# A change to a kernel

A Trainium2 kernel in Tile. Each change is traced through the code before it is run; then its result is given, and at the end why.

## The inputs

From the reference program:

~~~python
D_MODEL = 1024
BATCH = 1
SEQ = 256
DEPTH = 2
GRID_W = 64
CTX_LEN = 256
HEAD_DIM = 64
D_MIX = D_MODEL
D_RWKV = D_MIX // 2
D_CONV = D_MIX // 4
D_FOURIER = D_MIX - D_RWKV - D_CONV
N_RWKV_HEADS = D_RWKV // HEAD_DIM
N_CONV_GROUPS = D_CONV // HEAD_DIM
N_FOURIER_GROUPS = D_FOURIER // HEAD_DIM
D_DECAY_LORA = 64
D_AAA_LORA = 64
D_GATE_LORA = 128
D_FF = 2816
N_EXPERTS = 8
TOP_K = 2
D_FF_EXPERT = 3584
N_DENSE = (DEPTH + 1) // 2
N_MOE = DEPTH // 2
NORM_EPS = 1e-6
GN_EPS = 64e-5
POS_BASE = 10000.0
COL_SIZES = (D_RWKV, D_RWKV, D_DECAY_LORA, D_DECAY_LORA, D_AAA_LORA, D_AAA_LORA, D_RWKV, D_GATE_LORA,
             D_CONV, D_CONV, D_CONV, D_FOURIER)
D_STATE_COLS = 2 * D_RWKV + 2 * D_DECAY_LORA + 2 * D_AAA_LORA
D_IN = 4 * D_RWKV // 2 * 1 + D_RWKV + 2 * D_DECAY_LORA + 2 * D_AAA_LORA + D_GATE_LORA + 3 * D_CONV + D_FOURIER
kernel_name = "hybrid_rwkv7_shortconv_fourier_moe_dit"
_first_inputs = setup_inputs
_narrow_inputs = setup_inputs
~~~

The reference program's inputs, by name, type and shape:

~~~text
x: float32 [1, 256, 1024]
c: float32 [1, 1024]
ctx: float32 [1, 256, 1024]
c_ctx: float32 [1024]
ada_w: float32 [2, 1024, 6144]
ada_b: float32 [2, 6144]
norm_g: float32 [2, 4, 1024]
w_in: float32 [2, 1024, 2944]
w_out: float32 [2, 1024, 1024]
rwkv_mu: float32 [2, 2, 3, 512]
rwkv_mu_w: float32 [2, 2, 64]
rwkv_mu_a: float32 [2, 2, 64]
rwkv_w0: float32 [2, 2, 512]
rwkv_w2: float32 [2, 2, 64, 512]
rwkv_a0: float32 [2, 2, 512]
rwkv_a2: float32 [2, 2, 64, 512]
rwkv_g2: float32 [2, 128, 512]
rwkv_k_k: float32 [2, 512]
rwkv_k_a: float32 [2, 512]
rwkv_r_k: float32 [2, 8, 64]
rwkv_gn_w: float32 [2, 512]
rwkv_gn_b: float32 [2, 512]
conv_w: float32 [2, 3, 256]
ffn_w_gate: float32 [1, 1024, 2816]
ffn_w_up: float32 [1, 1024, 2816]
ffn_w_down: float32 [1, 2816, 1024]
router_w: float32 [1, 1024, 8]
router_b: float32 [1, 8]
moe_w_gate: float32 [1, 8, 1024, 3584]
moe_w_up: float32 [1, 8, 1024, 3584]
moe_w_down: float32 [1, 8, 3584, 1024]
~~~

## The kernel

This version passes the check below. Parts that the changes do not touch are left out, as marked.

~~~python
import math
from contextlib import ExitStack
import numpy as np
import concourse.bass as bass
import concourse.tile as tile
from concourse import mybir
F32 = mybir.dt.float32
F32R = mybir.dt.float32r
I32 = mybir.dt.int32
AF = mybir.ActivationFunctionType
OP = mybir.AluOpType
AX = mybir.AxisListType
PSUM = bass.MemoryType.PSUM
D = 1024
# ... lines 15 to 21 left out
EPS = 1e-6
# ... lines 23 to 32 left out
    blk = (p[:, None] // 64 == p[None] // 64).astype(f)
# ... lines 34 to 40 left out
    rs = np.zeros((128, 2, 128), f)
# ... lines 42 to 68 left out
class K:
    def __init__(self, nc, tc, A, out, dbg=None, stop=None):
        self.nc, self.tc, self.A, self.out = nc, tc, A, out
        self.dbg = dbg or {}
# ... lines 73 to 78 stand in the diff
    def pool(self, name, side="left", bufs=1):
        return self.tc.tile_pool(name=name, bufs=bufs, side=side, reuse_waits="tile")
    def ps(self, name="ps", tag="ch"):
        return self.psum.tile([128, 512], F32, name=self.nm(name), tag=tag, bufs={"ps": 1, "ch": 2, "sc": 2, "iv": 2, "fl": 1}[tag])
    def T(self, pool, shape, tag, dt=F32, bufs=None):
        return pool.tile(shape, dt, name=self.nm(tag), tag=tag, bufs=bufs)
    def split(self, hi, lo, src):
        self.nc.scalar.activation(hi, src, AF.Copy)
        self.nc.vector.tensor_tensor(lo, src, hi.bitcast(F32), op=OP.subtract)
    def mm3(self, ps, lh, ll, rh, rl, first, last):
        mm = self.nc.tensor.matmul
        mm(ps, lhsT=lh, rhs=rh, start=first, stop=False)
        mm(ps, lhsT=lh, rhs=rl, start=False, stop=False)
        mm(ps, lhsT=ll, rhs=rh, start=False, stop=last)
    def mm(self, ps, l, r, start=True, stop=True):
        self.nc.tensor.matmul(ps, lhsT=l, rhs=r, start=start, stop=stop)
    def tr(self, ps, src, n=128):
        self.nc.tensor.transpose(ps, src, self.ident[0:n, 0:n])
    def dump(self, name, ap):
        if name in self.dbg:
            self.nc.sync.dma_start(self.dbg[name], ap)
    def go(self):
        with ExitStack() as st:
            self.st = st
            self.const = st.enter_context(self.pool("const"))
            self.dram = st.enter_context(self.tc.tile_pool(name="dram", bufs=1, space=bass.MemoryType.DRAM))
# ... lines 105 to 122 stand in the diff
        self.c = c
        self.ident = c["ident"]
        self.ada = self.const.tile([128, 8, 32], F32, name="ada")
        nc.gpsimd.memset(self.ada, 0.0)
        with self.pool("cond", "right") as tmp:
# ... lines 128 to 130 left out
            cs = self.T(tmp, [16, 128], "cs")
            nc.scalar.activation(cs, cv, AF.Silu)
            p = self.ps()
# ... lines 134 to 140 stand in the diff
            nc.sync.dma_start(xs[1][:, t], A["x"][0, 128 * t:128 * t + 128])
        pos = self.T(tmp, [128, 2, D], "pos")
        nc.scalar.dma_start(pos, A["c_pos"].rearrange("(t p) d -> p t d", p=128))
        nc.vector.tensor_tensor(xs[1], xs[1], pos, op=OP.add)
    def params(self, l):
        nc, A = self.nc, self.A
        pr = self.const.tile([68, 128], F32, name=f"pr{l}", tag="pr")
# ... lines 148 to 167 left out
        H = self.const.tile([128, 68], F32, name=f"H{l}", tag="H")
        nc.vector.tensor_scalar(H, P, 0.5, None, op0=OP.mult)
        G = self.const.tile([128, 68], F32, name=f"G{l}", tag="G")
# ... lines 171 to 186 stand in the diff
            self.ksum = lp.tile([128, 4, 2], F32, name=f"ksum{l}", tag="ksum")
            for p in range(4):
                nc.vector.tensor_scalar(self.rones[:, p], blk, P[:, 48 + p:49 + p], None, op0=OP.mult)
                nc.vector.tensor_scalar(self.ksum[:, p], self.c["half"], P[:, 40 + p:41 + p], P[:, 40 + p:41 + p], op0=OP.mult, op1=OP.mult)
            hb = lp.tile([40, 512], F32, name=f"hb{l}", tag="hb")
# ... lines 192 to 197 left out
    def adaln(self, l, g, pool, nb=None, keep=False):
        nc, A = self.nc, self.A
        p = self.ps("ada", "fl")
        def rows(tag, fill, one):
# ... lines 202 to 206 left out
        def bias():
# ... lines 208 to 215 left out
        if keep:
            br, ng = bias(), rows("ng", 1.0, weight)
        for k in range(8):
            w = self.T(pool, [128, 2048], "wa" if keep else ("hi", "lo")[k % 2], bufs=nb if keep else None)
            nc.sync.dma_start(w, A["ada_w"][l, 128 * k:128 * k + 128, 2048 * g:2048 * g + 2048])
            for j in range(4):
                self.mm(p[32 * j:32 * j + 32], self.ada[:, k, :], w[:, 512 * j:512 * j + 512], k == 0, k == 7)
            yield
        if not keep:
            br = bias()
        out = self.T(pool, [128, 512], "ao") if keep else br
        nc.vector.tensor_tensor(out, p, br, op=OP.add)
        if keep:
            nc.vector.tensor_tensor(out, out, ng, op=OP.mult)
            self.ar0 = out
        else:
            nc.gpsimd.tensor_tensor(out, out, rows("u", 1.0, weight), op=OP.mult)
            nc.gpsimd.dma_start(self.ard[l, g], out)
    def mods(self, pool, l, g):
# ... lines 235 to 244 stand in the diff
        nc.vector.tensor_copy(t, v[:, j0:j0 + 2, :, 0:2])
        return t.rearrange("p h m s -> p (h m) s")
    def row_bcast(self, pool, tag, ar, j0, s):
        nc = self.nc
        t = self.T(pool, [128, D], tag)
        for h in range(2):
            j = j0 + h
            p = self.ps()
            self.mm(p, self.c["rows"][32 * j:32 * j + 32, 128 * s:128 * s + 128], ar[32 * j:32 * j + 32])
            nc.scalar.activation(t[:, 512 * h:512 * h + 512], p, AF.Copy)
        return t
    def rstd(self, pool, ss, n, eps, tag):
        nc = self.nc
        t = self.T(pool, list(ss.shape), tag)
        nc.vector.tensor_scalar(t, ss, 1.0 / n, eps, op0=OP.mult, op1=OP.add)
        nc.scalar.activation(t, t, AF.Sqrt)
        nc.vector.reciprocal(t, t)
        return t
    def norm_x(self, pool, xs, tts, in_place=False):
        nc = self.nc
        ss = self.T(pool, [128, 4], "ss")
        for t in tts:
            junk = self.T(pool, [128, D], "junk")
            nc.scalar.activation(junk, xs[t // 2][:, t % 2], AF.Square, accum_out=ss[:, t:t + 1])
        r = self.rstd(pool, ss[:, tts[0]:tts[-1] + 1], D, EPS, "rs")
        xn = None if in_place else self.T(pool, [128, 4, D], "xn")
        for i, t in enumerate(tts):
            x = xs[t // 2][:, t % 2]
            nc.vector.tensor_scalar(x if in_place else xn[:, t], x, r[:, i:i + 1], None, op0=OP.mult)
        return xn
    def x_T(self, pool, xs, fill):
        self.norm_x(pool, xs, [0, 1, 2, 3], True)
        xT = self.T(pool, [128, 8, 512], "xT")
        for k in range(8):
            p = self.ps("xT")
            for t in range(4):
                self.tr(p[:, 128 * t:128 * t + 128], xs[t // 2][:, t % 2, 128 * k:128 * k + 128])
            if k % 2:
                self.nc.scalar.activation(xT[:, k], p, AF.Copy)
            else:
# ... lines 285 to 390 stand in the diff
            w = self.T(pool, [128, 8, 128], "wf", bufs=nf)
            nc.sync.dma_start(w, A["w_in"][l, :, 128 * m:128 * m + 128].rearrange("(k p) n -> p k n", p=128))
            p = self.ps("z", tags[i % len(tags)])
            for k0 in range(0, 8, nk):
                wh = self.T(pool, [128, nk, 128], "wh", F32R, nw)
                wl = self.T(pool, [128, nk, 128], "wl", F32R, nw)
                self.split(wh, wl, w[:, k0:k0 + nk])
                for k in range(nk):
                    self.mm3(p[:, 0:256], wh[:, k], wl[:, k], hi[:, k0 + k], lo[:, k0 + k], k0 + k == 0, k0 + k == 7)
# ... lines 400 to 408 stand in the diff
        dft = self.T(pool, [128, 2, 2, 256], "wf", bufs=2)
        for i in range(2):
            nc.sync.dma_start(dft[:, i], A["c_dft256"][i].rearrange("(k p) n -> p k n", p=128))
        f = self.T(pool, [128, 2, 256], "u", bufs=2)
        nc.sync.dma_start(f, zd[21:23, :, s, 1:257].rearrange("m p n -> p m n"))
        gs = []
        for tt in range(2):
            p = self.ps("f1", "fl")
# ... lines 417 to 421 left out
        p = self.ps("f2", "fl")
# ... lines 423 to 431 left out
        rows, n = (1, 256) if s == 0 else (4, 64)
        for b in range(2):
# ... lines 434 to 444 left out
            V.scalar_tensor_tensor(y[:, :, 0:n - 1], hv[:, :, 1:n], w(2), y[:, :, 0:n - 1], op0=OP.mult, op1=OP.add)
            GP.tensor_tensor(g[:, 1], h[:, 1], g[:, 0], op=OP.mult)
            nc.gpsimd.dma_start(yd[:, s, b], g[:, 1])
        g = self.T(pool, [128, 256], "u", bufs=2)
        nc.sync.dma_start(g, zd[14, :, s, 1:257])
# ... lines 450 to 491 stand in the diff
        return ap if d == 0 else ap[..., ::-1]
    def window(self, s, g, d, m, n, tag, pt=slice(0, 128), bufs=2):
        t0 = self.region(g, d).start
        w = self.T(self.pre, [128, n, 130], tag, bufs=bufs)
        self.nc.sync.dma_start(w[pt], self.zd[m:m + n, pt, s, t0:t0 + 130].rearrange("m p n -> p m n"))
        return w
    def lerp(self, out, w, i, d, pt=slice(0, 128)):
        tmp = self.T(self.pre, [128, 128], "ltmp", bufs=2)
# ... lines 500 to 502 left out
    def keys(self, s, g):
        nc, pre = self.nc, self.pre
# ... lines 505 to 517 left out
        ss = self.T(pre, [128, 16], "kss")
# ... lines 519 to 526 left out
        p = self.ps("rt", tag)
# ... lines 528 to 536 left out
    def prelim(self, s, g, d, want):
        nc, pre = self.nc, self.pre
        P, H, G = self.P, self.H, self.G
        V, GP = nc.vector, nc.gpsimd
# ... lines 541 to 549 left out
        sg = self.tmp()
        ag = self.tmp()
        for (wt, xt, dst, b0) in ((self.w2, tw, sg, 24), (self.a2, ta, ag, 32)):
            pp = self.ps("lora", "ps")
            for p in range(4):
                self.mm(pp[:, 128 * p:128 * p + 128], wt[half, 128 * p:128 * p + 128], xt[half])
                nc.scalar.activation(dst[:, p], pp[:, 128 * p:128 * p + 128], AF.Tanh, scale=0.5,
# ... lines 557 to 565 stand in the diff
        nc.scalar.activation(di, cum, AF.Exp, scale=KAPPA)
        dc = self.T(pre, [128, 4, 2], "dc", bufs=6)
        V.tensor_copy(dc.rearrange("p a b -> p (a b)"), dx[:, :, 64])
        k = self.xk[d]
        kn = self.tmp()
        V.tensor_tensor(kn, k, self.head_bcast(self.kri[d], self.hb[0], "ps"), op=OP.mult)
        ar = self.T(pre, [128, 4, 2, 2, 64], "ar", bufs=4)
# ... lines 573 to 578 left out
        V.scalar_tensor_tensor(t1, v8(ag), 1.0, di, op0=OP.add, op1=OP.mult)
# ... lines 580 to 588 left out
        if want:
# ... lines 590 to 603 left out
            else:
                tb = self.tmp()
# ... lines 606 to 614 stand in the diff
                o = prep[d]
                for h in range(2):
                    p_ = self.ps("A", "iv")
                    hp = slice(64 * h, 64 * h + 64)
                    for p in range(4):
                        self.mm(p_[:, 128 * p:128 * p + n], o["bk"][hp, p, c].rearrange("p a b -> p (a b)"),
                                o["ar"][hp, p, c].rearrange("p a b -> p (a b)")[:, 0:n])
                    pv = p_.rearrange("p (a b) -> p a b", a=4)[:, :, 0:n]
# ... lines 623 to 644 stand in the diff
                nc.scalar.activation(bt.rearrange("p a b -> p (a b)"), p_, AF.Copy)
                r2 = self.T(rw, [128, 256], "R2", bufs=2)
                p_ = self.ps("R2", "sc")
                for p in range(4):
                    for h in range(2):
                        self.mm(p_[64 * h:64 * h + 64, 64 * p:64 * p + 64], AT[64:128, c, d, h, p, 0:64], uv[64:128, p, 64 * h:64 * h + 64])
                nc.scalar.activation(r2, p_[:, 0:256], AF.Copy)
                UV.append(uv), BT.append(bt), R2.append(r2)
            Sn = self.T(rw, [128, 2, 4, 64], "S", bufs=2)
            for d in range(2):
# ... lines 655 to 661 stand in the diff
                        for h in range(2):
                            hp = slice(64 * h, 64 * h + 64)
                            self.mm(p_[hp, 64 * p:64 * p + 64], ar[hp, p, c, 0], Sd[hp, p])
                for h in range(2):
                    hp = slice(64 * h, 64 * h + 64)
# ... lines 667 to 677 left out
                for p in range(4):
                    for h in range(2):
                        hp = slice(64 * h, 64 * h + 64)
# ... lines 681 to 699 left out
            self.Sst = Sn
        if want:
            self.readout(s, g, Y)
    def readout(self, s, g, Y):
        nc, pre = self.nc, self.pre
# ... lines 705 to 711 stand in the diff
                self.mm(pn[:, c:c + 2], sq[:, p], self.c["half"])
        ss = self.T(pre, [128, 16], "yss")
        V.tensor_scalar(ss, pn[:, 0:16], 1.0 / HD, GN_EPS, op0=OP.mult, op1=OP.add)
# ... lines 715 to 721 stand in the diff
    def inverse(self, AT):
        nc, rw = self.nc, self.rw
        V = nc.vector
        NU = 32
        ATu = AT.rearrange("p c d h q n -> p (c d h q) n")
# ... lines 727 to 738 left out
        tmp = self.T(rw, [64, 256], "itmp", bufs=1)
# ... lines 740 to 770 left out
        for r in range(4):
            o, i_ = ATu[0:32, r::4, 32:64], p[32 * r:32 * r + 32, 0:256].rearrange("p (a b) -> p a b", b=32)
            if r % 2:
# ... lines 774 to 805 stand in the diff
            for i in range(2):
                q = 2 * p2 + i
                pv = p[:, 256 * i:256 * i + 256]
                self.mm(pv, g2[:, 128 * q:128 * q + 128], sg)
# ... lines 810 to 815 stand in the diff
            for k2 in range(4):
                w = self.T(pool, [128, 2, 512], "wf", bufs=nf)
                nc.sync.dma_start(w, A["w_out"][l, (512 + 256 * k2) % D:(512 + 256 * k2) % D + 256, ns].rearrange("(k p) n -> p k n", p=128))
                for i in range(2):
                    k = (4 + 2 * k2 + i) % 8
                    wh = self.T(pool, [128, 512], "wh", F32R, 2)
                    wl = self.T(pool, [128, 512], "wl", F32R, 2)
                    self.split(wh, wl, w[:, i])
# ... lines 824 to 898 stand in the diff
        b = src.unsqueeze(3).to_broadcast([128, n, 8, 8])
        gt = self.T(pool, [128, n, 8, 8], "gt")
        eq = self.T(pool, [128, n, 8, 8], "eq")
        V.tensor_tensor(gt, a, b, op=OP.is_gt)
        V.tensor_tensor(eq, a, b, op=OP.is_equal)
# ... lines 904 to 906 left out
        V.tensor_tensor(gt, gt, eq, op=OP.add)
        r = self.T(pool, [128, n, 8], "rank")
        V.tensor_reduce(r, gt, axis=AX.X, op=OP.add)
        return r
    def moe(self, l):
        nc, A = self.nc, self.A
        V, T = nc.vector, self.T
        x = self.xs[1]
        with self.pool("moe") as mp:
            mc = T(mp, [128, 328], "mc")
# ... lines 917 to 990 left out
            with self.tc.tile_pool(name="psm", bufs=1, space=PSUM, reuse_waits="tile") as pp, self.pool("exp") as ep:
# ... lines 992 to 996 left out
        self.nc, self.A = k.nc, k.A
        self.h2, self.pq, self.gq, self.ei, self.iota = h2, pq, gq, ei, iota
    def T(self, shape, tag, dt=F32, bufs=1):
        return self.k.T(self.ep, shape, tag, dt, bufs)
    def ps(self, tag):
        return self.pp.tile([128, 512], F32, name=self.k.nm(tag), tag=tag, bufs={"tr": 2, "gu": 2, "dn": 4}[tag])
# ... lines 1003 to 1014 left out
        self.st = {}
# ... lines 1016 to 1018 left out
        ev, dn, prev, done = {}, {}, None, None
# ... lines 1020 to 1044 left out
        nc, k, V = self.nc, self.k, self.nc.vector
# ... lines 1046 to 1057 left out
        for k2 in range(4):
            for part in range(2):
                p = self.ps("tr")
# ... lines 1061 to 1087 left out
            p = self.ps("tr")
# ... lines 1089 to 1109 left out
        mm = self.nc.tensor.matmul
        mm(p, lhsT=lh[0], rhs=wh, start=first, stop=False)
# ... lines 1112 to 1117 left out
        nc, V = self.nc, self.nc.vector
        ps = {}
# ... lines 1120 to 1123 left out
                    ps[t] = self.ps("gu")
# ... lines 1125 to 1144 left out
            p = self.ps("tr")
# ... lines 1146 to 1158 left out
        for f2 in range(2):
# ... lines 1160 to 1163 left out
                    dn[t] = [self.ps("dn") for n in range(2)]
# ... lines 1165 to 1170 left out
        nc, V = self.nc, self.nc.vector
# ... lines 1172 to 1182 left out
                    p = self.ps("tr")
# ... lines 1184 to 1188 left out
        nc, V, k, y = self.nc, self.nc.vector, self.k, self.y
        x = k.xs[1]
        ss = self.T([128, 2], "oss")
# ... lines 1192 to 1195 left out
        ar = k.mods(self.ep, 1, 2)
        for h in range(2):
            p = self.ps("gu")
# ... lines 1199 to 1216 left out
    A = {n[3:]: nc.dram_tensor(n, a.shape, mybir.dt.from_np(a.dtype), kind="ExternalInput").ap() for n, a in arrays.items()}
# ... lines 1218 to 1221 left out
~~~

## The check

Each version is built for the chip and then run in the instruction-level simulator with its race detector on. The run must end, and the outputs must be finite and agree with the reference within bounds. A version can fail by a data race, a semaphore race, a deadlock, NaN or inf, wrong values, a read of memory that it has not written, or a refusal by the build. The simulator fills memory that was never written with NaN and refuses most reads of bytes that still belong to an earlier tile. Tile gives a tile its slot at its first write; tiles of one tag take their slots in the order in which the code first writes them, while other ready work may be reordered; a deadlock over slots is found when the kernel is built.

## Change 1, to the kernel above

~~~diff
--- before.py
+++ after.py
@@ -73,6 +73,7 @@
         self.stop = stop
         self.n = 0
         self.xs = None
+        self.mc = {}
     def nm(self, s):
         self.n += 1
         return f"{s}_{self.n}"
@@ -105,18 +106,14 @@
             self.psp = ExitStack()
             self.psum = self.psp.enter_context(self.tc.tile_pool(name="psum", bufs=4, space=PSUM, reuse_waits="tile"))
             self.start()
-            self.ard = self.dram.tile([2, 3, 128, 512], F32, name="ard")
-            for l in range(2):
-                if self.layer(l):
-                    self.psp.close()
-                    break
+            self.trunk()
     def chk(self, name):
         return self.stop == name
     def start(self):
         nc, A = self.nc, self.A
         c = {}
         for name, shape in (("ident", [128, 128]), ("mask", [128, 128]), ("cent", [128, 128]), ("half", [128, 2]),
-                            ("rows", [128, 256])):
+                            ("rows", [128, 256]), ("reset", [128, 512])):
             t = self.const.tile(shape, F32, name="k_" + name)
             (nc.scalar if name == "ident" else nc.gpsimd).dma_start(t, A["c_" + name])
             c[name] = t
@@ -134,7 +131,7 @@
             self.tr(p[:, 0:16], cs, 16)
             for s in range(2):
                 nc.vector.tensor_copy(self.ada[:, :, s], p[:, 8 * s:8 * s + 8])
-    def load_x(self, l, xs, tmp):
+    def load_x(self, xs, tmp):
         nc, A = self.nc, self.A
         for t in range(2):
             nc.sync.dma_start(xs[0][:, t], A["ctx"][0, 128 * t:128 * t + 128])
@@ -171,16 +168,14 @@
         nc.vector.tensor_scalar(G, P, -0.5, 1.0, op0=OP.mult, op1=OP.add)
         self.P, self.Q, self.R, self.H, self.G = P, Q, R, H, G
         lp = self.lp
-        self.reset = lp.tile([128, 512], F32, name=f"reset{l}", tag="reset")
-        d(self.reset, A["c_reset"])
         self.w2 = lp.tile([128, 512], F32, name=f"w2_{l}", tag="w2")
         d(self.w2, A["rwkv_w2"][l].rearrange("d r c -> (d r) c"))
         self.a2 = lp.tile([128, 512], F32, name=f"a2_{l}", tag="a2")
         d(self.a2, A["rwkv_a2"][l].rearrange("d r c -> (d r) c"))
-        with self.pool(f"wts{l}", "right") as tmp:
-            blk = self.T(tmp, [128, 128], "blk")
+        if True:
+            blk = self.T(self.fp, [128, 128], "u", bufs=2)
             d(blk, A["c_ones2"])
-            head = self.T(tmp, [40, 512], "head")
+            head = self.T(self.fp, [40, 512], "u", bufs=2)
             d(head[0:8], A["c_head"])
             d(head[32:40], A["c_head"])
             self.rones = lp.tile([128, 4, 128], F32, name=f"rones{l}", tag="rones")
@@ -235,10 +230,10 @@
         t = self.T(pool, [128, 512], "mods", bufs=2)
         self.nc.sync.dma_start(t, self.ard[l, g])
         return t
-    def mod_cols(self, name, ar, j0):
+    def mod_cols(self, name, ar, j0, tag="ch"):
         nc = self.nc
         t = self.const.tile([128, 2, 4, 2], F32, name=self.nm(name), tag=name)
-        p = self.ps()
+        p = self.ps("mc", tag)
         for m in range(4):
             self.tr(p[:, 128 * m:128 * m + 128], ar[:, 128 * m:128 * m + 128])
         v = p.rearrange("p (m j r) -> p j m r", m=4, r=32)
@@ -285,106 +280,183 @@
                 self.nc.vector.tensor_copy(xT[:, k], p)
             next(fill)
         return xT
-    def norm_T(self, pool, xs, his, los, sc, sh, tts, xT=None):
+    def norm_T(self, pool, xT, hl, sc, sh):
+        for s in range(2):
+            for k in range(8):
+                self.modulate(pool, hl[s][0][:, k], hl[s][1][:, k], xT[:, k, 256 * s:256 * s + 256], sc[:, k, s:s + 1], sh[:, k, s:s + 1])
+    def trunk(self):
+        nc, A = self.nc, self.A
+        dt = lambda n, shape: self.dram.tile(shape, F32, name=n)
+        self.ard = dt("ard", [2, 3, 128, 512])
+        self.zds = [dt(f"zd{l}", [23, 128, 2, 258]) for l in range(2)]
+        self.yds = [dt(f"yd{l}", [128, 2, 5, 256]) for l in range(2)]
+        self.x0 = dt("x0", [128, 2, D])
+        self.xd = [[dt(f"xd{l}{s}", [128, 2, D]) for s in range(2)] for l in range(2)]
+        rs = ExitStack()
+        self.lp = rs.enter_context(self.pool("lp"))
+        self.yp = rs.enter_context(self.pool("y"))
+        self.fp = rs.enter_context(self.pool("fl"))
+        self.acc = [self.T(self.yp, [128, 4, 256], f"acc{s}") for s in range(2)]
+        hl = [self.T(self.fp, [128, 8, 256], n, F32R) for n in ("hi", "lo")]
+        first = [0, 1, 2, 3, 8, 9, 4, 5, 6, 7] + list(range(10, 14))
+        with self.pool("hc", "right") as hp:
+            hc = [self.T(hp, [128, 8, 256], n, F32R) for n in ("hi", "lo")]
+            with self.pool("nrm", "right") as tmp:
+                xs = [self.T(tmp, [128, 2, D], f"x{s}") for s in range(2)]
+                self.load_x(xs, tmp)
+                mods = self.adaln(0, 0, tmp, 4, keep=True)
+                xT = self.x_T(tmp, xs, mods)
+                for _ in mods:
+                    pass
+                sh1 = self.mod_cols("sh1", self.ar0, 0)
+                sc1 = self.mod_cols("sc1", self.ar0, 2)
+                self.norm_T(tmp, xT, [hc, hl], sc1, sh1)
+            self.prs = rs.enter_context(ExitStack())
+            self.pre = self.prs.enter_context(self.pool("pre"))
+            self.params(0)
+            self.rwkv_start()
+            self.in_proj(0, 0, hp, *hc, first, 8, ("fl", "ch", "ch"), 3, 2)
+            self.prep(0)
+            self.in_proj(0, 0, hp, *hc, range(14, 23), 8, ("fl", "ch", "ch"), 3, 2)
+        with self.pool("rw", "right") as rw:
+            self.rw = rw
+            self.mixers(hl, first)
+        if self.stop in ("xa0", "xb0"):
+            rs.close()
+            self.psp.close()
+            return
+        self.prs.close()
+        self.tail(rs)
+    def mixers(self, hl, first):
+        fill = lambda l, s, h, ms: self.in_proj(l, s, self.fp, *h, ms, 4, ("fl",), 2, 2)
+        def ada(*gs):
+            for q in gs:
+                for _ in self.adaln(*q, self.fp):
+                    pass
+        self.scores(0)
+        self.prep(1)
+        self.scores(1)
+        self.scan(0)
+        fill(0, 1, hl, first + list(range(14, 23)))
+        self.prep(2)
+        ada((0, 1), (0, 2), (1, 0))
+        self.scores(2)
+        self.scan(1)
+        self.prep(3)
+        self.mix(0, 0)
+        self.positions()
+        yc = self.out_proj(0, 0, ("acc0", "y"))
+        self.scores(3)
+        self.scan(2)
+        self.scan(3)
+        self.mix(0, 1)
+        h = self.sub_end(0, yc, self.A["ctx"][0].rearrange("(t p) d -> p t d", p=128), (0, 1, 0), (0, 1, 2), (0, 2, 0), self.xd[0][0])
+        yc = self.ffn(h, ("acc0", "y"))
+        h = self.sub_end(0, yc, self.xd[0][0], (0, 2, 2), (1, 0, 0), (1, 0, 2), self.xd[1][0] if "xb0" in self.dbg else None)
+        fill(1, 0, h, first[:10])
+        yl = self.out_proj(0, 1, ("acc0", "y"))
+        h = self.sub_end(1, yl, self.x0, (0, 1, 0), (0, 1, 2), (0, 2, 0), self.xd[0][1])
+        self.dumpx("xa0")
+        if self.stop == "xa0":
+            return
+        self.params(1)
+        for i in (4, 5):
+            self.prep(i)
+            self.scores(i)
+        self.scan(4)
+        self.scan(5)
+        yl = self.ffn(h, ("acc0", "y"))
+        h = self.sub_end(1, yl, self.xd[0][1], (0, 2, 2), (1, 0, 0), (1, 0, 2), self.xd[1][1])
+        self.dumpx("xb0")
+        if self.stop == "xb0":
+            return
+        fill(1, 1, h, first)
+        for i in (6, 7):
+            self.prep(i)
+            self.scores(i)
+        fill(1, 1, h, range(14, 23))
+        self.scan(6)
+        self.scan(7)
+        ada((1, 1), (1, 2))
+        self.mix(1, 1)
+        self.yl = self.out_proj(1, 1, ("acc0", "y"))
+    def positions(self):
         nc = self.nc
-        if xT is None:
-            xn = self.norm_x(pool, xs, tts)
-        def one(s, k, p):
-            hi, lo = his[s][:, k], los[s][:, k]
-            h = self.T(pool, [128, 256], "h", bufs=4)
-            nc.scalar.activation(hi, p, AF.Identity, scale=sc[:, k, s:s + 1], bias=sh[:, k, s:s + 1])
-            nc.vector.tensor_scalar(h, p, sc[:, k, s:s + 1], sh[:, k, s:s + 1], op0=OP.mult, op1=OP.add)
-            nc.vector.tensor_tensor(lo, h, hi.bitcast(F32), op=OP.subtract)
-        for s in sorted({t // 2 for t in tts}):
-            for k in range(8):
-                if xT is not None:
-                    one(s, k, xT[:, k, 256 * s:256 * s + 256])
-                elif k % 2 == 0:
-                    p = self.ps("xT")
-                    for i in range(2):
-                        for t in range(2):
-                            self.tr(p[:, 256 * i + 128 * t:256 * i + 128 * t + 128], xn[:, 2 * s + t, 128 * (k + i):128 * (k + i) + 128])
-                    for i in range(2):
-                        one(s, k + i, p[:, 256 * i:256 * i + 256])
-    def layer(self, l):
-        nc, A = self.nc, self.A
-        last = l == 1
-        with ExitStack() as st:
-            self.lp = st.enter_context(self.pool(f"lp{l}"))
-            yp = st.enter_context(self.pool(f"y{l}"))
-            self.acc = [self.T(yp, [128, 4, 256], f"acc{s}") if s or not last else None for s in range(2)]
-            rs = ExitStack()
-            self.fp = rs.enter_context(self.pool(f"fl{l}"))
-            self.zd = self.dram.tile([23, 128, 2, 258], F32, name=f"zd{l}", tag="zd", bufs=2)
-            self.yd = self.dram.tile([128, 2, 5, 256], F32, name=f"yd{l}", tag="yd", bufs=2)
-            self.yr = self.dram.tile([128, 2, D], F32, name=f"yr{l}", tag="yr", bufs=2)
-            hl = [self.T(self.fp, [128, 8, 256], n, F32R) for n in ("hi", "lo")]
-            with self.pool(f"hc{l}", "right") as hp:
-                hc = [self.T(hp, [128, 8, 256], n, F32R) for n in ("hi", "lo")]
-                with self.pool(f"nrm{l}", "right") as tmp:
-                    if l == 0:
-                        xs = [self.T(tmp, [128, 2, D], f"x{s}") for s in range(2)]
-                        self.load_x(l, xs, tmp)
-                        mods = self.adaln(l, 0, tmp, 5, keep=True)
-                        xT = self.x_T(tmp, xs, mods)
-                        for _ in mods:
-                            pass
-                        ar = self.ar0
-                    else:
-                        xs, xT = self.xs, None
-                        self.xd = self.dram.tile([128, 2, D], F32, name="xd")
-                        nc.scalar.dma_start(self.xd, xs[1])
-                        ar = self.mods(tmp, l, 0)
-                    sh1 = self.mod_cols("sh1", ar, 0)
-                    sc1 = self.mod_cols("sc1", ar, 2)
-                    self.norm_T(tmp, xs, [hc[0], hl[0]], [hc[1], hl[1]], sc1, sh1, [0, 1, 2, 3], xT)
-                self.pre = rs.enter_context(self.pool(f"pre{l}"))
-                self.params(l)
-                self.rwkv_start(l)
-                late = 10 if last else 14
-                order = [0, 1, 2, 3, 8, 9, 4, 5, 6, 7] + list(range(10, 14))
-                self.in_proj(l, 0, hp, *hc, order[:late], 8, ("fl", "ch", "ch"), 3, 2)
-                self.prep(0)
-                self.in_proj(l, 0, hp, *hc, [] if last else range(14, 23), 8, ("fl", "ch", "ch"), 3, 2)
-            if last:
-                self.xp.close()
-            with self.pool(f"rw{l}", "right") as rw:
-                self.rw = rw
-                self.rwkv_all(l, last, lambda: self.in_proj(l, 1, self.fp, *hl, range(23), 4, ("fl",), 2, 2))
+        for t in range(2):
+            rows = slice(128 * t, 128 * t + 128)
+            x, p = [self.T(self.fp, [128, D], "wf", bufs=3) for i in range(2)]
+            nc.sync.dma_start(x, self.A["x"][0, rows])
+            nc.sync.dma_start(p, self.A["c_pos"][rows])
+            nc.gpsimd.tensor_tensor(x, x, p, op=OP.add)
+            nc.gpsimd.dma_start(self.x0[:, t], x)
+    def tail(self, rs):
+        with self.tc.tile_pool(name="xl", bufs=1, side="right", reuse_waits="tile") as xp:
+            x = self.T(xp, [128, 2, D], "xl")
+            self.nc.sync.dma_start(x, self.xd[1][1])
+            self.residual(1, self.yl, [x[:, t] for t in range(2)], (1, 1, 0))
             rs.close()
-            if self.chk(f"y{l}"):
-                return True
-            self.xp = ExitStack()
-            xl = self.xp.enter_context(self.pool("xl", "right"))
-            self.xs = [None if last else self.T(xl, [128, 2, D], "xc"), self.T(xl, [128, 2, D], "xl")]
-            if last:
-                nc.scalar.dma_start(self.xs[1], self.xd)
-            with self.pool(f"out{l}", "right") as op:
-                y = [None if last else self.T(op, [128, 2, D], "y0"), self.T(op, [128, 2, D], "y1")]
-                if not last:
-                    self.load_x(l, self.xs, op)
-                    nc.scalar.dma_start(y[0], self.yr)
-                    self.add_normed(op, y[0], l, 1, 0, [0, 1])
-                self.out_proj(l, 1, op, y[1], ("fl", "ps"), 3)
-                self.add_normed(op, y[1], l, 1, 0, [2, 3])
-        self.dumpx(f"xa{l}")
-        if self.chk(f"xa{l}"):
-            return self.leave()
-        if not last:
-            self.ffn(l)
-            self.dumpx(f"xb{l}")
-            if self.chk(f"xb{l}"):
-                return self.leave()
-        else:
-            self.moe(l)
-            self.xp.close()
-    def leave(self):
-        self.xp.close()
-        return True
+            self.xs = [None, x]
+            self.moe(1)
+    def squares(self, x):
+        ss = self.T(self.fp, [128, 2], "oss", bufs=2)
+        for t in range(2):
+            junk = self.T(self.fp, [128, D], "wf", bufs=3)
+            self.nc.scalar.activation(junk, x[t], AF.Square, accum_out=ss[:, t:t + 1])
+        return self.rstd(self.fp, ss, D, EPS, "ors")
+    def residual(self, s, y, x, gate):
+        nc = self.nc
+        r = self.squares(y)
+        l, g, j0 = gate
+        ar = self.T(self.fp, [128, 512], "u", bufs=2)
+        nc.sync.dma_start(ar, self.ard[l, g])
+        for h in range(2):
+            j = j0 + h
+            ns = slice(512 * h, 512 * h + 512)
+            p = self.ps("gb", ("fl", "ps")[h])
+            self.mm(p, self.c["rows"][32 * j:32 * j + 32, 128 * s:128 * s + 128], ar[32 * j:32 * j + 32])
+            for t in range(2):
+                nc.vector.scalar_tensor_tensor(y[t][:, ns], y[t][:, ns], r[:, t:t + 1], p, op0=OP.mult, op1=OP.mult)
+                nc.vector.tensor_tensor(x[t][:, ns], x[t][:, ns], y[t][:, ns], op=OP.add)
+    def sub_end(self, s, y, xres, gate, sh, sc, to):
+        nc, fp = self.nc, self.fp
+        x = []
+        for t in range(2):
+            x.append(self.T(fp, [128, D], "wf", bufs=3))
+            nc.sync.dma_start(x[t], xres[:, t])
+        self.residual(s, y, x, gate)
+        if to is not None:
+            for t in range(2):
+                nc.scalar.dma_start(to[:, t], x[t])
+        r = self.squares(x)
+        for t in range(2):
+            nc.vector.tensor_scalar(y[t], x[t], r[:, t:t + 1], None, op0=OP.mult)
+        sh, sc = [self.cols(*q) for q in (sh, sc)]
+        hi, lo = [self.T(fp, [128, 8, 256], n, F32R) for n in ("hi", "lo")]
+        for k in range(0, 8, 2):
+            p = self.ps("xT", ("fl", "ps")[k // 2 % 2])
+            for i in range(2):
+                for t in range(2):
+                    self.tr(p[:, 256 * i + 128 * t:256 * i + 128 * t + 128], y[t][:, 128 * (k + i):128 * (k + i) + 128])
+            for i in range(2):
+                self.modulate(fp, hi[:, k + i], lo[:, k + i], p[:, 256 * i:256 * i + 256], sc[:, k + i, s:s + 1], sh[:, k + i, s:s + 1])
+        return hi, lo
+    def cols(self, l, g, j0):
+        n = f"mc{l}{g}{j0}"
+        if n not in self.mc:
+            ar = self.T(self.fp, [128, 512], "u", bufs=2)
+            self.nc.sync.dma_start(ar, self.ard[l, g])
+            self.mc[n] = self.mod_cols(n, ar, j0, "fl")
+        return self.mc[n]
+    def modulate(self, pool, hi, lo, x, sc, sh):
+        nc = self.nc
+        h = self.T(pool, [128, 256], "h", bufs=2)
+        nc.scalar.activation(hi, x, AF.Identity, scale=sc, bias=sh)
+        nc.vector.tensor_scalar(h, x, sc, sh, op0=OP.mult, op1=OP.add)
+        nc.vector.tensor_tensor(lo, h, hi.bitcast(F32), op=OP.subtract)
     def dumpx(self, name):
         if name in self.dbg:
             for s in range(2):
-                self.nc.sync.dma_start(self.dbg[name][:, 2 * s:2 * s + 2], self.xs[s])
+                self.nc.sync.dma_start(self.dbg[name][:, 2 * s:2 * s + 2], self.xd[int(name[1] == "b")][s])
     def in_proj(self, l, s, pool, hi, lo, ms, nk, tags, nf, nw):
         nc, A = self.nc, self.A
         for i, m in enumerate(ms):
@@ -400,9 +472,9 @@
             z = self.T(pool, [128, 258], "u", bufs=2)
             nc.gpsimd.memset(z[:, 0:258:257], 0.0)
             nc.scalar.activation(z[:, 1:257], p[:, 0:256], AF.Copy)
-            nc.scalar.dma_start(self.zd[m, :, s], z)
-    def mix(self, s, pool):
-        nc, A, zd, yd = self.nc, self.A, self.zd, self.yd
+            nc.scalar.dma_start(self.zds[l][m, :, s], z)
+    def mix(self, l, s):
+        nc, A, zd, yd, pool = self.nc, self.A, self.zds[l], self.yds[l], self.fp
         V, GP, P = nc.vector, nc.gpsimd, self.P
         dft64 = self.T(pool, [128, 256], "wf", bufs=2)
         nc.sync.dma_start(dft64, A["c_dft64"])
@@ -450,42 +522,16 @@
         nc.scalar.activation(g, g, AF.Tanh, scale=0.5)
         GP.tensor_scalar(g, g, 0.5, 0.5, op0=OP.mult, op1=OP.add)
         nc.gpsimd.dma_start(yd[:, s, 4], g)
-    def rwkv_start(self, l):
-        self.want = [l == 0, True]
-        self.todo = [(s, g) for s in range(2) for g in range(2)]
-        self.pr = {}
+    def rwkv_start(self):
+        self.todo = [(l, s, g, (l, s) != (1, 0)) for l in range(2) for s in range(2) for g in range(2)]
+        self.pr, self.at = {}, {}
     def prep(self, i):
-        s, g = self.todo[i]
+        l, s, g, want = self.todo[i]
+        self.zd = self.zds[l]
         self.keys(s, g)
-        self.pr[i] = [self.prelim(s, g, d, self.want[s]) for d in range(2)]
-    def rwkv_all(self, l, last, in_proj):
-        self.Sst = None
-        want, todo, pr, prep = self.want, self.todo, self.pr, self.prep
-        def ada(*gs):
-            for q in gs:
-                for _ in self.adaln(*q, self.fp):
-                    pass
-        sc = {0: self.scores(pr[0], want[0])}
-        prep(1)
-        for i in range(4):
-            s, g = todo[i]
-            if i < 3:
-                sc[i + 1] = self.scores(pr[i + 1], want[todo[i + 1][0]])
-            self.scan(want[s], s, g, pr[i], sc[i])
-            if i == 0:
-                in_proj()
-            if i < 2:
-                prep(i + 2)
-            if i == 0:
-                ada(*([(1, 1)] if last else [(0, 1), (0, 2)]))
-            if i == 1:
-                if not last:
-                    self.mix(0, self.fp)
-                    self.out_proj(l, 0, self.fp, None, ("fl", "ps"), 2)
-                self.mix(1, self.fp)
-                ada((1, 2) if last else (1, 0))
+        self.pr[i] = [self.prelim(s, g, d, want) for d in range(2)]
     def tmp(self, a=4):
-        return self.T(self.pre, [128, a, 512 // a], "t", bufs=6)
+        return self.T(self.pre, [128, a, 512 // a], "t", bufs=5)
     def region(self, g, d):
         return slice(128 * g, 128 * g + 128) if d == 0 else slice(128 * (1 - g), 128 * (1 - g) + 128)
     def rd(self, ap, d):
@@ -557,9 +603,9 @@
                                      bias=col(H, b0 + 4 * d + p))
         V.tensor_scalar(sg, sg, 0.5, 0.5, op0=OP.mult, op1=OP.add)
         cum = self.tmp(8)
-        V.tensor_tensor_scan(cum.rearrange("p a b -> p (a b)"), self.reset, sg.rearrange("p a b -> p (a b)"),
+        V.tensor_tensor_scan(cum.rearrange("p a b -> p (a b)"), self.c["reset"], sg.rearrange("p a b -> p (a b)"),
                              0.0, op0=OP.mult, op1=OP.add)
-        dx = self.T(pre, [128, 8, 65], "dx", bufs=2)
+        dx = self.T(pre, [128, 8, 65], "dx", bufs=1)
         GP.memset(dx[:, :, 0:1], 1.0)
         nc.scalar.activation(dx[:, :, 1:65], cum, AF.Exp, scale=-KAPPA)
         di = self.tmp(8)
@@ -606,9 +652,9 @@
                 V.tensor_tensor(tb, pv, xv, op=OP.mult)
                 GP.tensor_tensor(reg, tb, reg, op=OP.add)
         return dict(ar=ar, bk=bk, xv=xv, dc=dc)
-    def scores(self, prep, want):
+    def scores(self, i):
         nc, rw = self.nc, self.rw
-        n = 128 if want else 64
+        prep, n = self.pr[i], 128 if self.todo[i][3] else 64
         AT = self.T(rw, [128, 2, 2, 2, 4, 128], "AT", bufs=2)
         for c in range(2):
             for d in range(2):
@@ -623,22 +669,24 @@
                     mv = self.c["mask"].unsqueeze(1)[:, :, 0:n].to_broadcast([128, 4, n])
                     nc.vector.tensor_tensor(AT[:, c, d, h, :, 0:n], pv, mv, op=OP.mult)
         self.inverse(AT)
-        return AT
-    def scan(self, want, s, g, prep, AT):
+        self.at[i] = AT
+    def scan(self, i):
         nc, rw = self.nc, self.rw
+        l, s, g, want = self.todo[i]
+        prep, AT = self.pr.pop(i), self.at.pop(i)
         V = nc.vector
         Y = self.T(rw, [128, 2, 4, 128], "Y") if want else None
         for c in range(2):
             zero = s == 0 and g == 0 and c == 0
             BT, UV, R2 = [], [], []
             for d in range(2):
-                uv = self.T(rw, [128, 4, 128], "UV", bufs=4)
+                uv = self.T(rw, [128, 4, 128], "UV", bufs=2)
                 p_ = self.ps("V", "sc")
                 for p in range(4):
                     self.mm(p_[64 * (p % 2):64 * (p % 2) + 64, 64 * (p - p % 2):64 * (p - p % 2) + 128], prep[d]["xv"][:, p, 64 * c:64 * c + 64], self.c["cent"])
                 for i in range(2):
                     nc.scalar.activation(uv[64:128, i::2], p_[64 * i:64 * i + 64, 0:256].rearrange("p (a b) -> p a b", a=2), AF.Copy)
-                bt = self.T(rw, [128, 4, 128], "BT", bufs=3)
+                bt = self.T(rw, [128, 4, 128], "BT", bufs=2)
                 p_ = self.ps("BT", "sc")
                 for p in range(4):
                     self.tr(p_[:, 128 * p:128 * p + 128], prep[d]["bk"][:, p, c].rearrange("p a b -> p (a b)"))
@@ -655,7 +703,7 @@
                 ar, dc = prep[d]["ar"], prep[d]["dc"]
                 Sd = None if zero else self.Sst[:, d]
                 uv = UV[d]
-                Ra = self.T(rw, [64, 2, 256], "Ra", bufs=2)
+                Ra = self.T(rw, [64, 2, 256], "Ra", bufs=1)
                 p_ = None if zero else self.ps("Ra", "ch")
                 if not zero:
                     for p in range(4):
@@ -705,7 +753,7 @@
         V = nc.vector
         pn = self.ps("yn", "sc")
         for d in range(2):
-            sq = self.T(self.rw, [128, 4, 128], "rt", bufs=1)
+            sq = self.tmp()
             nc.scalar.activation(sq, Y[:, d], AF.Square)
             for p in range(4):
                 c = 8 * d + 2 * p
@@ -715,7 +763,7 @@
         ri = self.T(pre, [40, 2, 128], "kri", bufs=2)[32:40]
         self.rsqrt_rows(ss, ri, "sc")
         for d in range(2):
-            t = self.T(self.rw, [128, 4, 128], "rt", bufs=1)
+            t = self.tmp()
             V.tensor_tensor(t, Y[:, d], self.head_bcast(ri[:, d], self.hb[1], "sc"), op=OP.mult)
             reg = self.rd(self.acc[s][:, :, self.region(g, d)], d)
             nc.gpsimd.tensor_tensor(reg, t, reg, op=OP.add)
@@ -774,32 +822,19 @@
                 V.tensor_scalar(o, i_, -1.0, None, op0=OP.mult)
             else:
                 nc.scalar.activation(o, i_, AF.Copy, scale=-1.0)
-    def add_normed(self, pool, y, l, g, j0, tts):
-        nc = self.nc
-        ss = self.T(pool, [128, 4], "oss", bufs=2)
-        for i, t in enumerate(tts):
-            junk = self.T(pool, [128, D], "ojunk")
-            nc.scalar.activation(junk, y[:, i], AF.Square, accum_out=ss[:, i:i + 1])
-        r = self.rstd(pool, ss[:, 0:len(tts)], D, EPS, "ors")
-        ar = self.mods(pool, l, g)
-        gb = {s: self.row_bcast(pool, f"gb{s}", ar, j0, s) for s in sorted({t // 2 for t in tts})}
-        for i, t in enumerate(tts):
-            x = self.xs[t // 2][:, t % 2]
-            nc.vector.scalar_tensor_tensor(y[:, i], y[:, i], r[:, i:i + 1], gb[t // 2], op0=OP.mult, op1=OP.mult)
-            nc.vector.tensor_tensor(x, x, y[:, i], op=OP.add)
-    def out_proj(self, l, s, pool, y, tags, nf):
-        nc, A = self.nc, self.A
+    def out_proj(self, l, s, ytags):
+        nc, A, pool, tags, nf = self.nc, self.A, self.fp, ("fl", "ps"), 3
         hi = self.T(pool, [128, 8, 256], "hi", F32R)
         lo = self.T(pool, [128, 8, 256], "lo", F32R)
         for k2 in range(2):
             f = self.T(pool, [128, 2, 256], "u", bufs=2)
-            nc.sync.dma_start(f, self.yd[:, s, 2 * k2:2 * k2 + 2])
+            nc.sync.dma_start(f, self.yds[l][:, s, 2 * k2:2 * k2 + 2])
             ks = slice(4 + 2 * k2, 6 + 2 * k2)
             self.split(hi[:, ks], lo[:, ks], f)
         g2 = self.T(pool, [128, 512], "wh", bufs=2)
         nc.sync.dma_start(g2, A["rwkv_g2"][l])
         sg = self.T(pool, [128, 256], "u", bufs=2)
-        nc.sync.dma_start(sg, self.yd[:, s, 4])
+        nc.sync.dma_start(sg, self.yds[l][:, s, 4])
         acc = self.acc[s]
         for p2 in range(2):
             p = self.ps("gate", tags[p2])
@@ -810,6 +845,7 @@
                 nc.vector.scalar_tensor_tensor(acc[:, q], acc[:, q], self.R[:, 56 + q:57 + q], pv, op0=OP.add, op1=OP.mult)
             ks = slice(2 * p2, 2 * p2 + 2)
             self.split(hi[:, ks], lo[:, ks], acc[:, ks])
+        y = self.outputs(ytags)
         for n in range(2):
             ns = slice(512 * n, 512 * n + 512)
             ps = [self.ps("o", tags[t]) for t in range(2)]
@@ -824,75 +860,53 @@
                     for t in range(2):
                         self.mm3(ps[t], hi[:, k, 128 * t:128 * t + 128], lo[:, k, 128 * t:128 * t + 128], wh, wl, k == 4, k == 3)
             for t in range(2):
-                if y is not None:
-                    nc.scalar.activation(y[:, t, ns], ps[t], AF.Copy)
-                else:
-                    u = self.T(pool, [128, 512], "u", bufs=2)
-                    nc.scalar.activation(u, ps[t], AF.Copy)
-                    nc.scalar.dma_start(self.yr[:, t, ns], u)
-    def ffn(self, l):
-        nc, A = self.nc, self.A
-        tts = [0, 1, 2, 3]
-        with self.pool(f"ffn{l}") as fp:
-            sh2 = self.mod_cols("sh2", self.mods(fp, l, 1), 2)
-            sc2 = self.mod_cols("sc2", self.mods(fp, l, 2), 0)
-            hi = self.T(fp, [128, 8, 512], "hi", F32R)
-            lo = self.T(fp, [128, 8, 512], "lo", F32R)
-            with self.pool(f"fnrm{l}") as tmp:
-                self.norm_T(tmp, self.xs, [hi[:, :, 256 * s:256 * s + 256] for s in range(2)], [lo[:, :, 256 * s:256 * s + 256] for s in range(2)], sc2, sh2, tts)
-            with self.pool(f"ffb{l}") as fb:
-                y = self.T(fb, [128, 4, D], "yr")
-                for hf in range(2):
-                    ah = self.T(fb, [128, 11, 512], "ah", F32R)
-                    al = self.T(fb, [128, 11, 512], "al", F32R)
-                    for f2 in range(0, 11, 2):
-                        n = min(2, 11 - f2)
-                        c0 = 1408 * hf + 128 * f2
-                        ws = []
-                        for name in ("ffn_w_gate", "ffn_w_up"):
-                            w = self.T(fb, [128, 8, 128 * n], "wf", bufs=3)
-                            nc.sync.dma_start(w, A[name][0, :, c0:c0 + 128 * n].rearrange("(k p) n -> p k n", p=128))
-                            ws.append(w)
-                        for i in range(n):
-                            f = f2 + i
-                            pss = []
-                            for w in ws:
-                                wh = self.T(fb, [128, 8, 128], "wh", F32R, 2)
-                                wl = self.T(fb, [128, 8, 128], "wl", F32R, 2)
-                                self.split(wh, wl, w[:, :, 128 * i:128 * i + 128])
-                                p = self.ps("gu")
-                                for k in range(8):
-                                    self.mm3(p, wh[:, k], wl[:, k], hi[:, k], lo[:, k], k == 0, k == 7)
-                                pss.append(p)
-                            a = self.T(fb, [128, 512], "a", bufs=2)
-                            nc.scalar.activation(a, pss[0], AF.Silu)
-                            nc.vector.tensor_tensor(a, a, pss[1], op=OP.mult)
-                            self.split(ah[:, f], al[:, f], a)
-                    for n in range(2):
-                        ps = {t: self.ps("dn", ("iv", "iv", "sc", "sc")[t]) for t in tts}
-                        for f4 in range(0, 11, 4):
-                            nf = min(4, 11 - f4)
-                            r0 = 1408 * hf + 128 * f4
-                            w = self.T(fb, [128, nf, 512], "wf", bufs=3)
-                            nc.sync.dma_start(w, A["ffn_w_down"][0, r0:r0 + 128 * nf, 512 * n:512 * n + 512].rearrange("(k p) n -> p k n", p=128))
-                            for f2 in range(0, nf, 2):
-                                m = min(2, nf - f2)
-                                wh = self.T(fb, [128, m, 512], "wh", F32R, 2)
-                                wl = self.T(fb, [128, m, 512], "wl", F32R, 2)
-                                self.split(wh, wl, w[:, f2:f2 + m])
-                                for t in tts:
-                                    for i in range(m):
-                                        f = f4 + f2 + i
-                                        self.mm3(ps[t], ah[:, f, 128 * t:128 * t + 128], al[:, f, 128 * t:128 * t + 128],
-                                                 wh[:, i], wl[:, i], f == 0, f == 10)
-                        for t in tts:
-                            yy = y[:, t, 512 * n:512 * n + 512]
-                            if hf == 0:
-                                nc.scalar.activation(yy, ps[t], AF.Copy)
-                            else:
-                                nc.vector.tensor_tensor(yy, yy, ps[t], op=OP.add)
-                with self.pool(f"fend{l}") as tmp:
-                    self.add_normed(tmp, y, l, 2, 2, tts)
+                nc.scalar.activation(y[t][:, ns], ps[t], AF.Copy)
+        return y
+    def outputs(self, tags):
+        return [self.T(self.yp if n == "acc0" else self.fp, [128, D], n) for n in tags]
+    def ffn(self, h, tags):
+        nc, A, fp = self.nc, self.A, self.fp
+        hi, lo = h
+        y = self.outputs(tags)
+        for f0 in range(0, 22, 4):
+            nf = min(4, 22 - f0)
+            ah, al = [self.T(fp, [128, 4, 256], n, F32R) for n in ("ah", "al")]
+            for i in range(nf):
+                f = f0 + i
+                p = self.ps("gu", ("fl", "ps")[i % 2])
+                for u, name in enumerate(("ffn_w_gate", "ffn_w_up")):
+                    w = self.T(fp, [128, 8, 128], "wf", bufs=3)
+                    nc.sync.dma_start(w, A[name][0, :, 128 * f:128 * f + 128].rearrange("(k p) n -> p k n", p=128))
+                    for k0 in (0, 4):
+                        wh = self.T(fp, [128, 4, 128], "wh", F32R, 2)
+                        wl = self.T(fp, [128, 4, 128], "wl", F32R, 2)
+                        self.split(wh, wl, w[:, k0:k0 + 4])
+                        for k in range(4):
+                            self.mm3(p[:, 256 * u:256 * u + 256], wh[:, k], wl[:, k], hi[:, k0 + k], lo[:, k0 + k], k0 + k == 0, k0 + k == 7)
+                a = self.T(fp, [128, 256], "h", bufs=2)
+                nc.scalar.activation(a, p[:, 0:256], AF.Silu)
+                nc.vector.tensor_tensor(a, a, p[:, 256:512], op=OP.mult)
+                self.split(ah[:, i], al[:, i], a)
+            for n in range(2):
+                ns = slice(512 * n, 512 * n + 512)
+                ps = [self.ps("dn", ("fl", "ps")[t]) for t in range(2)]
+                for f2 in range(0, nf, 2):
+                    r0 = 128 * (f0 + f2)
+                    w = self.T(fp, [128, 2, 512], "wf", bufs=3)
+                    nc.sync.dma_start(w, A["ffn_w_down"][0, r0:r0 + 256, ns].rearrange("(k p) n -> p k n", p=128))
+                    for i in range(2):
+                        wh = self.T(fp, [128, 512], "wh", F32R, 2)
+                        wl = self.T(fp, [128, 512], "wl", F32R, 2)
+                        self.split(wh, wl, w[:, i])
+                        for t in range(2):
+                            ts_ = slice(128 * t, 128 * t + 128)
+                            self.mm3(ps[t], ah[:, f2 + i, ts_], al[:, f2 + i, ts_], wh, wl, f2 + i == 0, f2 + i == nf - 1)
+                for t in range(2):
+                    if f0 == 0:
+                        nc.scalar.activation(y[t][:, ns], ps[t], AF.Copy)
+                    else:
+                        nc.vector.tensor_tensor(y[t][:, ns], y[t][:, ns], ps[t], op=OP.add)
+        return y
     def ranks(self, pool, src, n, lt):
         V = self.nc.vector
         a = src.unsqueeze(2).to_broadcast([128, n, 8, 8])
~~~

### Trace

**Step 1. Hunks in order.**
- `self.mc = {}`; `reset` becomes a const tile, 2 KiB, and leaves `lp`.
- `load_x` loses `l`. `params` takes `blk` and `head` from `self.fp`, tag `u`.
- `mod_cols` gains a PSUM tag.
- `norm_T` and `layer` give way to `trunk`, `mixers`, `positions`, `tail`, `squares`, `residual`, `sub_end`, `cols`, `modulate`. The DRAM tiles are `ard`, `zds`, `yds`, `x0`, `xd`.
- `in_proj` and `mix` index DRAM by layer. `rwkv_start` lists eight items, and `prep`, `scores`, `scan` take an index.
- Depths: `t` 6 to 5, `dx` 2 to 1, `UV` 4 to 2, `BT` 3 to 2, `Ra` 2 to 1; `rt` becomes `t`.
- `out_proj` returns y tiles in `acc0` and `y`. `ffn` is rewritten for one 256-token stream.

**Step 2. Do the untagged DRAM tiles share a slot?** `dt` calls `self.dram.tile(shape, F32, name=n)` with bufs=1 and no tag. In the passing `start`, five const tiles are made in one loop as `t` with only `name="k_" + name`, in a pool of bufs=1, and all stay live. The name therefore separates them, and `zd0`, `zd1`, `xd00` to `xd11` are separate.

**Step 3. Is every DRAM read preceded by a write?**
- `zds[0]`, s=0: 14 blocks precede `prep(0)`, and 14..22 follow before `mix(0, 0)`. For s=1, `first + 14..22` is filled before `prep(2)`.
- `zds[1]`, s=0 gets only `first[:10]`. Its items 4 and 5 have want False, and the old code also filled ten blocks there. For s=1, 14 blocks precede `prep(6)`, and 14..22 precede `mix(1, 1)`.
- `x0` is written by `positions`, then read by `sub_end(1, yl, self.x0, ...)`. `xd[0][0]` and `xd[0][1]` are written by the first `sub_end` of each stream and read by its second. `xd[1][1]` is written before `tail`.
- `ard`: (0,1), (0,2), (1,0) precede the first `sub_end`; (1,1), (1,2) precede `tail`. Gate (0,1,0), shift (0,1,2), scale (0,2,0) match the old operands, as do (0,2,2), (1,0,0), (1,0,2).

**Step 4. `hi`/`lo` of `fl`, one slot each.** Order of tiles: `hl`, last read by `fill(0, 1, ...)`; `adaln` weights, [128,2048] = 8 KiB, equal to 8*256*4; `out_proj(0,0)`; `sub_end`, read by `ffn`; `sub_end`, read by `fill(1,0)`; `out_proj(0,1)`; `sub_end`, read by the second `ffn`; `sub_end`, read by both `fill(1,1)` calls; `adaln`; `out_proj(1,1)`. Each new first write comes after the last read of the tile before it. No cycle appears.

**Step 5. Can `acc0` be overwritten while `self.acc[0]` is needed?** `out_proj(0,0)` runs after `scan(1)` and `mix(0,0)`. Its `self.split(hi[:, ks], lo[:, ks], acc[:, ks])` is the last read, and y[0] is first written by the later Copy. Items 2 and 3 use `acc[1]`. Items 4 and 5 have `(l, s) != (1, 0)` False, so `if want: self.readout(s, g, Y)` is skipped, and the `if want:` of `prelim` holds the region write. Both tiles are 4 KiB. The old accumulator is dead by then.

**Step 6. Does the shadowed `i` in `scan` matter?** `for i in range(2)` rewrites it, but `self.todo[i]`, `self.pr.pop(i)` and `self.at.pop(i)` ran earlier. In `scores` the printed loops use c, d, h, p, so `self.at[i] = AT` keeps its index. `AT` has two slots: 0, 1, then 2 after `scan(0)`, 3 after `scan(1)`; later 4,5 and 6,7 as pairs. The state for item 4 takes `zero` True at c=0, so layer 1 starts afresh.

**Step 7. Reduced depths.** `UV` and `BT` have one tile per direction per c, both held through the second d loop. Two slots suffice: c=1 waits for reads that stand earlier in code. `Ra` is made and used inside one d. `dx` serves one direction and is read into `dc` in that direction. For `t`, the visible lives are sg, ag, cum; then ag, cum, di; then ag, di, kn, t1. Four or fewer are visible at once. Lines 573 to 603 may add others and are left out, so the exact maximum is not known. In `readout` one tile is held at a time.

**Step 8. `wf` in `sub_end`.** x[0] and x[1] hold two slots. Each `junk` takes the third and frees it after Square. The second junk needs a slot while both x tiles live; slots come from a free pool, so the one just freed serves. With three slots this runs. Is three what the tag gets? `fill` and `mix` ask for two under the same tag, `positions`, `out_proj`, `squares` and `ffn` for three. No printed line says how the builder merges differing depths. This stays the main uncertainty, without a printed line that makes it a fault.

**Step 9. `ffn` arithmetic.** 22 blocks: f0 = 0, 4, ..., 20; nf = 4 five times, then 2. First trip: `ah[:, 0..3]`, start at `f2 + i == 0`, stop at 3. Middle trip f0=8 adds into y. Last trip: blocks 20, 21, rows 2560..2815 of 2816, stop at 1; `ah[:, 2:4]` is not read. Gate and up share a bank in columns 0:256 and 256:512. The up group's first matmul clears the written bits for the whole bank, though not its data (the Trainium skill, PSUM page). The gate group has already reached k0+k == 7 when u=1 begins, so no partial sum is lost. Silu reads one PSUM operand, and the product reads one PSUM and one SBUF operand, both legal.

**Step 10. `fl` and `ps` banks.** The tags total 1+2+2+2+1 = 8 banks. `residual` takes fl then ps, `cols` takes fl, and the transposes alternate, each consumed before its tag returns. `out_proj` and `dn` hold both while no third tile of those tags is wanted. `modulate` reads one bank from ScalarE and VectorE; Tile serialises a same-bank pair of two engines within a tensor, so no collision arises.

**Step 11. `residual`, `cols`, `params`.** y times r times p, with p the only PSUM input; `rows` and `ar` both start at partition 32j. `cols` caches in const under distinct tags, so no slot is retaken. `params(1)` comes after `out_proj(0,1)`, the last user of the old `R`, and after every layer-0 `prep`, `mix` and `readout`. `blk` and `head` fit two `u` slots; lines 192 to 197 are left out.

**Step 12. Pools and space.** Left side stacks const, lp, y, fl, pre. `prs.close()` precedes `tail`, and `rs.close()` unwinds fl, y, lp while `xl` stands on the right. `fl` grows by about 18 KiB (wf, h, ah, al, y), and the `t`, `dx`, `UV`, `BT`, `Ra`, `rt` cuts return about 14. The total cannot be formed from the printed lines.

**Step 13. Weighing.** No definite fault was met. Possible ones are the mixed depth of `wf`, the unseen lives of `t`, and space. The riskiest new access is y[0] in the slot of `self.acc[0]`, closed by the split in `out_proj` before it and by want False for items 4 and 5. The forecast is a pass, with slot deadlock or a build refusal as the alternatives.

Verdict before the run: it passes the check (chance of passing: 66 in 100).

### Result

The version was refused by the build.

~~~text
AssertionError: In a pool, same tags must have the same bufs, align_bytes and offset, but bufs 3 != 2 or align_bytes 32 != 32 or offset None != None for wf
  line 323, in trunk: self.mixers(hl, first)
  line 347, in mixers: self.positions()
  line 387, in positions: x, p = [self.T(self.fp, [128, D], "wf", bufs=3) for i in range(2)]
  line 85, in T: return pool.tile(shape, dt, name=self.nm(tag), tag=tag, bufs=bufs)
~~~

## Trying a fix

Step 8 raised mixed depth without calling it a fault: `positions` asks for 3 where `fill` and `mix` had fixed `wf` at 2. The added 3s must become 2; since `sub_end` then holds both slots, `squares` needs its scratch in `hi`, dead there, which avoids a third 4 KiB slot.

~~~diff
--- before.py
+++ after.py
@@ -385,5 +385,5 @@
         for t in range(2):
             rows = slice(128 * t, 128 * t + 128)
-            x, p = [self.T(self.fp, [128, D], "wf", bufs=3) for i in range(2)]
+            x, p = [self.T(self.fp, [128, D], "wf", bufs=2) for i in range(2)]
             nc.sync.dma_start(x, self.A["x"][0, rows])
             nc.sync.dma_start(p, self.A["c_pos"][rows])
@@ -401,5 +401,5 @@
         ss = self.T(self.fp, [128, 2], "oss", bufs=2)
         for t in range(2):
-            junk = self.T(self.fp, [128, D], "wf", bufs=3)
+            junk = self.T(self.fp, [128, D], "hi")
             self.nc.scalar.activation(junk, x[t], AF.Square, accum_out=ss[:, t:t + 1])
         return self.rstd(self.fp, ss, D, EPS, "ors")
@@ -422,5 +422,5 @@
         x = []
         for t in range(2):
-            x.append(self.T(fp, [128, D], "wf", bufs=3))
+            x.append(self.T(fp, [128, D], "wf", bufs=2))
             nc.sync.dma_start(x[t], xres[:, t])
         self.residual(s, y, x, gate)
@@ -824,5 +824,5 @@
                 nc.scalar.activation(o, i_, AF.Copy, scale=-1.0)
     def out_proj(self, l, s, ytags):
-        nc, A, pool, tags, nf = self.nc, self.A, self.fp, ("fl", "ps"), 3
+        nc, A, pool, tags, nf = self.nc, self.A, self.fp, ("fl", "ps"), 2
         hi = self.T(pool, [128, 8, 256], "hi", F32R)
         lo = self.T(pool, [128, 8, 256], "lo", F32R)
@@ -876,5 +876,5 @@
                 p = self.ps("gu", ("fl", "ps")[i % 2])
                 for u, name in enumerate(("ffn_w_gate", "ffn_w_up")):
-                    w = self.T(fp, [128, 8, 128], "wf", bufs=3)
+                    w = self.T(fp, [128, 8, 128], "wf", bufs=2)
                     nc.sync.dma_start(w, A[name][0, :, 128 * f:128 * f + 128].rearrange("(k p) n -> p k n", p=128))
                     for k0 in (0, 4):
@@ -893,5 +893,5 @@
                 for f2 in range(0, nf, 2):
                     r0 = 128 * (f0 + f2)
-                    w = self.T(fp, [128, 2, 512], "wf", bufs=3)
+                    w = self.T(fp, [128, 2, 512], "wf", bufs=2)
                     nc.sync.dma_start(w, A["ffn_w_down"][0, r0:r0 + 256, ns].rearrange("(k p) n -> p k n", p=128))
                     for i in range(2):
~~~

Every printed `wf` request in `self.fp` now asks for 2, matching `fill` and `mix`. The two residual tiles of `sub_end` fill them, while the 4 KiB scratch fits the 8 KiB `hi` slot between the last read of one `hi` tile and the first write of the next. No space is added. The build stopped early, so the unseen lives of `t`, the space total and another tag's depth may still fail; a pass is somewhat likelier. Chance of passing: 62 in 100.

The patched version passed the check.

The pass confirms that every `wf` request in `self.fp` agrees at 2 and that `hi` can hold the scratch; it was not run on a chip, and no hunk was tested alone. The patch cures the fault for the check. It gives up the third `wf` slot in `out_proj` and `ffn`. "The added 3s must become 2" is too strong: raising `fill` and `mix` to 3 would also make the printed depths agree.

## Why change 1 failed

Within one pool, all tiles of one tag must have the same `bufs`, `align_bytes` and `offset`; the builder asserts this rule, and here only `bufs` differed. Before the change the printed `wf` requests in the `fl` pool came from `in_proj`, `mix` and `out_proj`, all at 2. Depth 3 stood in other pools, `hp`, `op` and `fb`, where it met no 2. The change brought the work of `op` and `fb` into `self.fp` and kept depth 3 for it; the new `positions` also asks for 3 and is the first such request that the build meets.

On a chip. The build refuses this version, so no program exists and nothing reaches a chip.

The trace in hindsight. Step 8 reached the question and left it open: it listed both depths, asked "Is three what the tag gets?", and found no printed line that settles how they merge. Step 13 then forecast a pass with that open.

The printed code hinted at one depth per tag in a pool. `in_proj`, which serves more than one pool, takes the depths of `wf` and `wh` as the parameters `nf` and `nw`, and `ps` looks up one fixed depth per tag.

Step 8 is right that the second `junk` needs a slot while both x tiles live. With two `wf` slots that scratch would wait on tiles still in use, so lowering the depth alone would not have been enough; the patched version moves it to `hi`.

Step 1 slips in naming `norm_T` among what is replaced: a shorter `norm_T` stays, and `trunk` calls it. Step 4 holds; the `adaln` weights differ from `hi` and `lo` in dtype, but the kernel before the change already shared those tags.

The 18 KiB of Step 12 counts 4 for the third `wf` slot, which the patched version does without, 2 for `h` and 4 each for `ah`, `al` and `y`. Space did not refuse that version. Step 7's open question about the lives of `t` is unchanged in it, and it builds.

To carry over. When a change moves helpers into a shared pool or adds requests there, list every request for each tag in that pool with its `bufs`, passing parameters through to numbers; two different depths are a refusal by the builder's assertion.
